# A change to a kernel

A Trainium2 kernel in raw Bass. Each change is traced through the code before it is run; then its result is given, and at the end why.

## The inputs

From the reference program:

~~~python
D_MODEL = 1024
BATCH = 1
SEQ = 512
DEPTH = 2
GRID_W = 64
CTX_LEN = 256
N_AB = (DEPTH + 1) // 2
N_C = DEPTH // 2
A_HEADS = 8
A_KV_HEADS = 2
A_HEAD_DIM = 64
A_WIDTH = A_HEADS * A_HEAD_DIM
A_KV_WIDTH = A_KV_HEADS * A_HEAD_DIM
WINDOW = 128
Q_BLOCK = WINDOW
ROPE_BASE = 10000.0
B_WIDTH = D_MODEL // 2
CONV_W = 3
AB_IN_WIDTH = 2 * A_WIDTH + 2 * A_KV_WIDTH + 4 * B_WIDTH
AB_OUT_WIDTH = A_WIDTH + B_WIDTH
C_HEADS = 8
C_KEY_DIM = 128
C_VAL_DIM = D_MODEL // C_HEADS
C_F_WIDTH = C_HEADS * C_KEY_DIM
C_I_WIDTH = C_HEADS * C_VAL_DIM
C_IN_WIDTH = 3 * C_F_WIDTH + 2 * C_I_WIDTH
CHUNK = 32
DEEPNORM_ALPHA = (2 * DEPTH) ** 0.25
DEEPNORM_BETA = (8 * DEPTH) ** -0.25
LN_EPS = 1e-5
RMS_EPS = 1e-6
N_EVEN = (DEPTH + 1) // 2
N_ODD = DEPTH // 2
HEAD_DIM = 64
ATT_HEADS = D_MODEL // (2 * HEAD_DIM)
ATT_WIDTH = ATT_HEADS * HEAD_DIM
ROPE_DIM = HEAD_DIM // 4
ROPE_THETA = 500000.0
DILATED_BRANCHES = ((128, 1), (512, 4), (2048, 16))
ATT_BLOCK = 128
NEG_INF = -1e30
def setup_inputs(seed=0):
    out = dict(first_inputs(seed))
    for name, value in second_inputs(seed + 1).items():
        if name != "x":
            out[name + "_2"] = value
    return out
def setup_inputs(seed=0):
    import zlib
    import numpy as np
    out = dict(_drawn_inputs(seed))
    spreads = {}
    factors = {'ctx': 3.771,
     'sink_ab': 64.0,
     'gnorm_c': 6.724,
     's5_a_re_2': 200.0,
     'rg_conv_b_2': 3.287,
     'rg_b_r_2': 62.602,
     'rg_b_i_2': 26.327,
     's5_a_im_2': 30.32,
     's5_log_dt_2': 36.08,
     's5_b_re_2': 42.248,
     's5_b_im_2': 40.176,
     's5_c_re_2': 41.632,
     's5_c_im_2': 40.872}
    for name, (base, spread) in spreads.items():
        noise = np.random.default_rng([zlib.crc32(name.encode()), seed]).standard_normal(out[name].shape)
        drawn = base * np.exp(spread * noise) if base else spread * noise
        out[name] = __import__('jax').numpy.asarray(drawn.astype(out[name].dtype))
    for name, factor in factors.items():
        out[name] = (out[name] * factor).astype(out[name].dtype)
    return out
~~~

## The kernel

This version passes the check below. Parts that the changes do not touch are left out, as marked.

~~~python
from contextlib import ExitStack
import numpy as np
import concourse.bass as bass
from concourse import mybir
F32 = mybir.dt.float32
U32 = mybir.dt.uint32
I32 = mybir.dt.int32
ALU = mybir.AluOpType
ACT = mybir.ActivationFunctionType
AX = mybir.AxisListType
P = 128
D = 1024
KD = D // P
L = 512
LC = 256
TL = L // P
TC = LC // P
LT = L + LC
HEADS = 8
DH = 64
# ... lines 21 to 24 left out
RMS_EPS = 1e-6
FFN = 2816
KF = FFN // P
WC = 256
WSLOTS = 3
HH = 2
# ... lines 31 to 37 left out
    at, out = 0, {}
# ... lines 39 to 99 left out
def program(nc, a, out, stop=99):
    lay, tw = table_layout()
    ctx = ExitStack()
    with ctx:
        sems = {}
        def sem(name):
            if name not in sems:
                sems[name] = ctx.enter_context(nc.semaphore(name))
            return sems[name]
# ... lines 109 to 115 left out
        def view(at, *dims, name="part"):
            made_views[0] += 1
            t = nc.alloc_sbuf_tensor_at(f"{name}{made_views[0]}", [P, *dims], F32, offset=base + 4 * at)
            return t[(slice(None),) * (1 + len(dims))]
        TAB = view(take_words(tw), tw, name="tables")
        def tab(name, lo=0, hi=None):
            s, e = lay[name]
            return TAB[:, s + lo:(e if hi is None else s + hi)]
        IDENT, ONES = tab("ident"), tab("ones")
        VEC = view(take_words(256), 256, name="vectors")
        MOD = view(take_words(96), 2, 24, 2, name="mods")
        SC = view(take_words(16), KD, 2, name="silu_cond")
        SM = view(take_words(512), 512, name="small")
# ... lines 129 to 133 left out
        X = view(x_at, 6, D, name="resid")
        ht_at = take_words(KD * LT)
        HT = view(ht_at, KD, LT, name="acts")
# ... lines 137 to 143 left out
        filled = sem("psum_filled")
        emptied = {"v": sem("dve_emptied"), "a": sem("act_emptied")}
        units, order, by_engine = {}, [], {"v": 0, "a": 0}
# ... lines 147 to 174 left out
        HSC = [view(at, TL * HH, P, name="h_scores") for at in (bc_at, w + 19456)]
        xc = x_at + 4 * D
        HS = view(xc, 5, HH, P, name="h_states")
# ... lines 178 to 197 stand in the diff
        EV = view(w + 4096, TL, AW, name="e_v")
        EU = view(w + 6144, 4, L, name="e_u")
# ... lines 200 to 207 left out
        CH, PAIRS, SC_ = 4, 16, 32
# ... lines 209 to 211 left out
        SHR = [view(w + 6144 + 512 * i, 4, P, name="s_hr") for i in range(2)]
        SHI = [view(w + 7168 + 512 * i, 4, P, name="s_hi") for i in range(2)]
        SBR, SBI = view(gt_at, 4, P, name="s_br"), view(gt_at + 512, 4, P, name="s_bi")
# ... lines 215 to 230 left out
        SPR = view(w + 20480, 32, 16, name="s_par")
        SD = view(w + 20992, 16, name="s_d")
        SROW = TAB[:, lv_at:lv_at + P]
# ... lines 234 to 240 stand in the diff
        X_SUM = lambda t: SM[:, 336 + t:337 + t]
        EPS_RMS, EPS_LN = SM[:, 348:349], SM[:, 349:350]
        POST_INV, PRE_INV = lambda t: SM[:, 340 + t:341 + t], lambda t: SM[:, 344 + t:345 + t]
        def parts(name, at, *dims):
            return nc.alloc_sbuf_tensor_at(name, [P, *dims], mybir.dt.float32r, offset=base + 4 * at)
        W_HI = parts("weights_hi", hi_at, 2, KD, WC)
# ... lines 247 to 254 stand in the diff
        X_LO = parts("input_lo", x_at + 4 * D + KD * L, KD, L)
        NT = view(w, KD, L, name="normed")
        HALVES = ((0, 6), (6, KF // 2))
        F_HI = [parts(f"hidden_hi{i}", w + 2 * i * L, 2, L) for i in range(6)]
        F_LO = [parts(f"hidden_lo{i}", w + (12 + 2 * i) * L, 2, L) for i in range(6)]
# ... lines 260 to 263 left out
        splits = []
# ... lines 265 to 271 left out
        def wide(v):
            return v.rearrange("p k (h n) -> p (k h n)", h=1).rearrange("p (k n) -> p k n", k=4)
# ... lines 274 to 289 left out
            def link(self, ins):
                ins.then_inc(self.sem, 1)
                self.n += 1
                self.eng.wait_ge(self.sem, self.n)
        def read_of(label):
            _, e, k = units[label]
            return emptied[e], k
        def product_filled(unit):
            return sem("products_filled"), products[unit] + 1
        def product_emptied(unit):
            return sem("products_emptied"), products[unit] + 1
        def product_bank(unit):
            return obank[products[unit] % 2]
        def fill_of(label):
            return filled, units[label][0] + 1
        def bank(label):
            return ring[units[label][0] % 3]
# ... lines 307 to 314 left out
        V_C, V_CC, V_BADA, V_CONV, V_NPRE, V_NFFN = 0, 8, 16, 64, 76, 92
# ... lines 316 to 335 left out
        for u, unit in enumerate(AB_UNITS):
# ... lines 337 to 378 left out
        def _(pe):
            def take(label, engine):
                n = len(order)
                if n >= 3:
                    e, k = units[order[n - 3]][1:]
                    pe.wait_ge(emptied[e], k)
                by_engine[engine] += 1
                units[label] = (n, engine, by_engine[engine])
                order.append(label)
                return ring[n % 3]
# ... lines 389 to 400 left out
            def gemm_f(name, wt, c0, n, ctx_on, eng, lat_on=True, pieces=None, lhs=None, rhs=HT):
# ... lines 402 to 411 left out
                if ctx_on:
                    ps = take(name + ".ctx", eng)
                    for m in range(mts):
                        for k in range(KD):
                            last = pe.matmul(ps[:, m * LC:(m + 1) * LC], lhs(wv, k, m), rhs[:, k, L:LT],
# ... lines 417 to 428 stand in the diff
                pe.wait_ge(hi_done, len(hi_list))
                pe.wait_ge(sem("w_lo"), len(splits))
                return w_hi, w_lo
            def tile_end(last, name, c, t):
                if t % 2:
                    last.then_inc(filled, 1)
# ... lines 435 to 453 stand in the diff
                            for k in ks:
# ... lines 455 to 461 stand in the diff
                            used_now(last)
                    used_with_unit()
            def first_split_f(name, pieces, eng, hi_ready, lo_ready):
                hi, lo = split_chunk(name, pieces, by="v")
                ps = take(name + ".lat", eng)
# ... lines 467 to 485 left out
            def split_f(name, pieces, eng, ctx_on, xh, xl, by="a", ready=None):
                hi, lo = split_chunk(name, pieces, by=by)
                for part, t0, n in ((".lat", 0, L), (".ctx", L, LC))[:2 if ctx_on else 1]:
                    ps = take(name + part, eng)
                    for m in range(2):
                        ms, o = slice(m * P, (m + 1) * P), ps[:, m * n:(m + 1) * n]
# ... lines 492 to 527 left out
            def turn_tiles(name, src, tiles, eng, at=None):
                for t in tiles:
                    ps = take(f"{name}{t}", eng)
                    for k in range(KD):
                        x = at(t, k) if at else src[:, t, k * P:(k + 1) * P]
                        last = pe.transpose(ps[:, k * P:(k + 1) * P], x, IDENT)
                    last.then_inc(filled, 1)
# ... lines 535 to 703 left out
            def product(unit):
                kind, key, part = unit
# ... lines 706 to 730 left out
            def levels(st, i):
                d = STEPS[st][1]
                pe.wait_ge(sem("hg_w"), 7 * st + i + 1)
                ps = take(f"lv{st}.{i}", "v")
                W = HW[(7 * st + i) % 2]
                for j in range(TL * HH):
                    c4, h = divmod(j, HH)
                    wt = W[:, h, c4 * P:(c4 + 1) * P]
# ... lines 739 to 741 left out
            def inside(hb):
                I_ = HI[hb % 2]
                pe.wait_ge(*read_of(f"lv{2 * hb + 1}.6"))
                ps = take(f"oo{hb}", "v")
                for j in range(TL * HH):
                    ch, h = divmod(j, HH)
# ... lines 748 to 753 stand in the diff
            for st, (hb, d) in enumerate(STEPS):
                b, q = st % 2, hb % 2
# ... lines 756 to 762 left out
                pe.wait_ge(*product_emptied(("q", hb, 1)))
# ... lines 764 to 782 left out
                for part, chs in enumerate((seq[0:4], seq[4:5])):
                    pe.wait_ge(*read_of(f"kt{st}.{part}"))
# ... lines 785 to 803 left out
                last.then_inc(filled, 1)
# ... lines 805 to 821 stand in the diff
            pe.wait_ge(*read_of("n1.3"))
            we = a["ev_w_in_2"][0]
            kt_at = lambda p: HT[:, p // 2, L + P * (p % 2):L + P * (p % 2) + P]
            def s5_turns(label, src, ps0, eng):
                ps = take(label, eng)
# ... lines 827 to 923 left out
            pe.wait_ge(*read_of("ev1.t0"))
# ... lines 925 to 931 stand in the diff
                norm_turns(n, N_DIAG)
                for what, half, c in ffn_steps():
                    c0, c1 = HALVES[half]
# ... lines 935 to 941 left out
                    eng = "v" if half else "a"
                    pair = [take(f"fm{l}{half}{c}.{g}", eng) for g in range(2)]
                    f0 = 0
# ... lines 945 to 951 stand in the diff
                        for t in range(TL):
                            o = pair[t // 2][:, t % 2 * 512:(t % 2 + 1) * 512]
                            ts = slice(t * P, (t + 1) * P)
                            for k in range(kt):
# ... lines 956 to 975 left out
            for nm, wt in (("r", a["rg_w_r_2"][0]), ("i", a["rg_w_i_2"][0])):
# ... lines 977 to 984 left out
                    last.then_inc(filled, 1)
# ... lines 986 to 992 stand in the diff
        @block.sync
        def _(sp):
            sp.dma_start(TAB[:, 0:TAB_FIRST], a["tables"][:, 0:TAB_FIRST]).then_inc(sem("tables_in"), 16)
            for c0, rows, n in ROWS:
                r = c0 % P
                sp.dma_start(VR[r:r + n, c0 // P, :], rows).then_inc(sem("rows_in"), 16)
            sp.dma_start(X[:, 0:TL, :], a["x"][0].rearrange("(t p) n -> p t n", p=P)).then_inc(sem("x_in"), 16)
            sp.dma_start(X[:, TL:6, :], a["ctx"][0].rearrange("(t p) n -> p t n", p=P)).then_inc(sem("x_in"), 16)
            for n, (pieces, kt) in enumerate(chunks):
                if n == 10:
                    sp.dma_start(TAB[:, TAB_FIRST:tw], a["tables"][:, TAB_FIRST:tw]).then_inc(sem("tables_in"), 16)
                if n >= WSLOTS:
                    sp.wait_ge(*released[n - WSLOTS])
                if n == mod_no[1, 3]:
                    sp.wait_ge(*fill_of("cg1.11"))
                    sp.dma_start(X[:, 0:TL, :], a["x"][0].rearrange("(t p) n -> p t n", p=P)).then_inc(sem("x_in"), 16)
                    sp.dma_start(X[:, TL:6, :], a["ctx"][0].rearrange("(t p) n -> p t n", p=P)).then_inc(sem("x_in"), 16)
                for c0, m, src in pieces:
                    slot = WR[:, n % WSLOTS]
                    sp.dma_start(wide(slot)[:, 0:m, :] if c0 is None else slot[:, 0:kt, c0:c0 + m], src).then_inc(wload[n % WSLOTS], 16)
        @block.scalar
        def _(act):
# ... lines 1015 to 1021 left out
            def hi_upto(name):
                while made["a"] <= split_no[name]:
                    i = made["a"]
                    made["a"] += 1
                    slot, kt, w_hi, loaded, count_, by, done, _ = splits[i]
                    if by == "v":
                        continue
                    act.wait_ge(loaded, count_)
                    if i >= 2:
                        act.wait_ge(*released[split_chunks[i - 2]])
                    act.activation(w_hi[:, 0:kt, :], WR[:, slot, 0:kt, :], ACT.Copy).then_inc(done, 1)
            def bcast_row(dst, src):
                return act.dma_start(dst, src.partition_broadcast(P))
# ... lines 1035 to 1134 left out
            def y_hi(qt):
                ts = slice(qt * P, (qt + 1) * P)
# ... lines 1137 to 1160 left out
            def ln_root(k, t0, t1):
                act.wait_ge(sem("ln_var"), k)
                act.activation(SM[:, 96 + t0:96 + t1], SM[:, 96 + t0:96 + t1], ACT.Sqrt).then_inc(sem("ln_root"), 1)
# ... lines 1164 to 1166 left out
            for t in (1, 3, 5):
                act.wait_ge(*fill_of(f"h1.{t}"))
                j = 0 if t < TL else 1
                for k in range(KD):
                    ins = act.activation(HT[:, k, t * P:(t + 1) * P], bank(f"h1.{t}")[:, k * P:(k + 1) * P], ACT.Identity,
                                         bias=MOD[:, 1, k, j:j + 1], scale=MOD[:, 1, 8 + k, j:j + 1])
# ... lines 1173 to 1179 stand in the diff
            def take_product(unit):
                kind, k, part = unit
                act.wait_ge(*product_filled(unit))
                ps = product_bank(unit)
                two = ps[:, :].rearrange("p (t c) -> p t c", t=2)
                if kind == "z" and part < 2:
                    ins = act.activation(HZ[k % 2][:, part, 0:L], ps[:, 0:L], ACT.Copy)
                elif kind == "z":
                    ins = act.activation(HZ[k % 2][:, :, L:LT], two, ACT.Copy)
                elif kind == "q":
                    ins = act.activation(HQ[k % 2][:, part, :], ps[:, 0:L], ACT.Silu)
# ... lines 1191 to 1197 stand in the diff
                t = HT_[st % 2]
                act.wait_ge(sem("hg_abs"), st + 1)
                link(act.activation(t[:, :, :], t[:, :, :], ACT.Exp, scale=-1.0))
                act.activation(t[:, :, :], t[:, :, :], ACT.Ln, bias=ONES[:, 0:1]).then_inc(sem("hg_ln"), 1)
            PL = [SM[:, 352 + 12 * b:364 + 12 * b].rearrange("p (h c) -> p h c", h=HH) for b in range(2)]
            def keys(st):
                if st >= 2:
                    act.wait_ge(sem("hg_w"), 7 * (st - 1))
                act.wait_ge(*product_emptied(("z", st, 2)))
                act.activation(HK[st % 2][:, :, :], HZ[st % 2][:, :, :], ACT.Sigmoid, scale=-1.0).then_inc(sem("hg_k"), 1)
            def state_factors(st):
# ... lines 1209 to 1211 left out
                if d:
                    act.wait_ge(sem("hg_excl"), STEPS[st][0] + 1)
                    act.activation(HZ[b][:, :, :], HP[b][:, :, :], ACT.Exp)
                act.wait_ge(sem("hg_k"), st + 1)
                for h in range(HH):
                    for c in range(TL if d else TL + TC):
                        cs = slice(c * P, (c + 1) * P)
                        last = act.activation((HT_ if d else HZ)[b][:, h, cs], HP[b][:, h, cs], ACT.Exp, scale=-1.0, bias=PL[b][:, h, c:c + 1])
                if d == 0:
                    last = act.activation(HT_[b][:, :, 0:L], HP[b][:, :, 0:L], ACT.Exp)
                last.then_inc(sem("hg_exps"), 1)
# ... lines 1223 to 1228 stand in the diff
            log1p_exp(0)
            for part in range(2):
                take_product(("q", 0, part))
            for part in range(3):
# ... lines 1233 to 1236 left out
            for st, (hb, d) in enumerate(STEPS):
                more = st + 1 < len(STEPS)
# ... lines 1239 to 1244 left out
                for part, n in enumerate((4 * HH, HH)):
                    act.wait_ge(*fill_of(f"kt{st}.{part}"))
                    act.activation(HKT[part][:, :, :], bank(f"kt{st}.{part}")[:, 0:n * P].rearrange("p (h c) -> p h c", h=n),
# ... lines 1248 to 1253 stand in the diff
                between(2)
                if more:
# ... lines 1256 to 1264 left out
                if more:
                    level_exp(7 * st + 7)
# ... lines 1267 to 1295 stand in the diff
            act.activation(pr(6), pr(6), ACT.Sin)
            act.activation(pr(7), pr(7), ACT.Sin).then_inc(sem("s5_sc"), 1)
            hi_upto("y11.1")
            if stop <= 2:
                return
            def square_part(i, c, t, src, junk):
                act.activation(junk[:, t, c * 512:(c + 1) * 512], src, ACT.Square, scale=INV_SQRT_D, accum_out=SUMS(t, c)).then_inc(sem("part_squares"), 1)
                if c:
                    act.wait_ge(sem("part_squares"), 8 * i + 4 + t + 1)
                    act.wait_ge(sem("first_sums"), i + 1)
                    act.activation(POST_INV(t), SUMS(t, 1), ACT.Sqrt, bias=SUMS(t, 0)).then_inc(sem("post_roots"), 1)
            def square_x(n, t, junk):
                act.wait_ge(sem(f"x{n + 1}_ready"), t + 1)
                act.activation(junk[:, t % junk.shape[1], :], X[:, t, :], ACT.Square, scale=INV_SQRT_D, accum_out=X_SUM(t)).then_inc(sem("x_squares"), 1)
                act.wait_ge(sem("x_squares"), 4 * (n - 1) + t + 1)
                act.activation(PRE_INV(t), X_SUM(t), ACT.Sqrt, bias=EPS_RMS).then_inc(sem("x_roots"), 1)
# ... lines 1312 to 1327 left out
            def s5_weights(k):
                act.wait_ge(*fill_of(f"sw{k}1"))
                act.activation(SWT[k][:, 8:16, :], bank(f"sw{k}1")[:, :].rearrange("p (j c) -> p j c", j=8),
                               ACT.Copy).then_inc(emptied["a"], 1)
# ... lines 1332 to 1456 left out
        def _(dve):
# ... lines 1458 to 1704 left out
                last.then_inc(sem("hg_w"), 1)
# ... lines 1706 to 1718 left out
            def level_scores(st, i):
                hb, d = STEPS[st]
# ... lines 1721 to 1748 left out
            def across(st):
                hb, d = STEPS[st]
                dve.wait_ge(*fill_of(f"oi{st}"))
# ... lines 1752 to 1757 left out
                dve.wait_ge(*read_of(f"oi{st}"))
            def inside(hb):
                dve.wait_ge(*fill_of(f"oo{hb}"))
                o = HO[:, :, hb * WC:(hb + 1) * WC]
                dve.scalar_tensor_tensor(out=o, in0=bank(f"oo{hb}")[:, :].rearrange("p (t c) -> p t c", t=TL), scalar=QS, in1=o,
# ... lines 1763 to 1770 stand in the diff
            for st, (hb, d) in enumerate(STEPS):
                more = st + 1 < len(STEPS)
# ... lines 1773 to 1784 left out
                if more:
                    abs_z(st + 1)
                level_operand(7 * st + 4)
# ... lines 1788 to 1815 stand in the diff
            def sine_args(ang, s_, c_, tmp, ready):
                link(dve.tensor_scalar(tmp, ang, 1.0 / TWO_PI, MAGIC, ALU.mult, ALU.add))
# ... lines 1818 to 1831 left out
            def s5_angles():
                dve.wait_ge(sem("s5_c_in"), 32)
                dve.wait_ge(*fill_of("cy3"))
                for k, sg in ((0, 1.0), (1, -1.0)):
# ... lines 1836 to 1845 stand in the diff
                sine_args(pr(4), pr(6), pr(7), pr(8), "s5_ang")
                dve.wait_ge(sem("s5_ang"), 1)
            def s5_weights():
                mul(pr(8), pr(0), pr(0))
                mul(pr(9), pr(1), pr(1))
                add(pr(8), pr(8), pr(9))
                link(dve.reciprocal(pr(8), pr(8)))
                dve.wait_ge(sem("s5_sc"), 1)
                mul(pr(9), pr(5), pr(7))
                link(dve.tensor_scalar(pr(9), pr(9), -1.0, None, ALU.add))
                mul(pr(10), pr(5), pr(6))
                mul(pr(11), pr(9), pr(0))
                mul(pr(12), pr(10), pr(1))
                add(pr(11), pr(11), pr(12))
                mul(pr(11), pr(11), pr(8))
                mul(pr(12), pr(10), pr(0))
                mul(pr(13), pr(9), pr(1))
                sub(pr(12), pr(12), pr(13))
                mul(pr(12), pr(12), pr(8))
                mul(pr(9), pr(5), pr(7))
            def s5_inputs():
                dve.wait_ge(sem("s5_b_in"), 32)
                wr, wi = (pr(k).unsqueeze(2).to_broadcast([P, 16, 16]) for k in (11, 12))
                mul(SQ[0], SBRAW[0], wr)
                mul(SQ[1], SBRAW[1], wi)
                sub(SQ[0], SQ[0], SQ[1])
                mul(SQ[1], SBRAW[0], wi)
                mul(SQ[2], SBRAW[1], wr)
                add(SQ[1], SQ[1], SQ[2])
                for k in range(2):
# ... lines 1876 to 1888 stand in the diff
                if t % 2:
                    ins.then_inc(emptied["v"], 1)
                    dve.wait_ge(*read_of(f"y1{c}.{t // 2}"))
# ... lines 1892 to 1906 left out
            def scaled_diag(n, t, diag):
                dve.wait_ge(sem("x_roots"), 4 * (n - 1) + t + 1)
                link(dve.reciprocal(PRE_INV(t), PRE_INV(t)))
                dve.tensor_scalar(diag[:, t, :], IDENT, PRE_INV(t), None, ALU.mult).then_inc(sem("norm_diag"), 1)
# ... lines 1911 to 1941 left out
            def mixer_norm(i, name, count, G, ahead, n, v0):
# ... lines 1943 to 1949 left out
                    updated(i, t, G)
                tile_norms(made, n, N_DIAG, NT, v0)
# ... lines 1952 to 1957 stand in the diff
                return
            def s5_turned_c():
# ... lines 1960 to 2096 left out
            def hi_upto(name):
                while made["v"] <= split_no[name]:
                    i = made["v"]
                    made["v"] += 1
                    slot, kt, w_hi, loaded, count_, by, done, _ = splits[i]
                    if by == "a":
                        continue
                    dve.wait_ge(loaded, count_)
                    dve.wait_ge(*released[split_chunks[i - 2]])
                    dve.tensor_copy(w_hi[:, 0:kt, :], WR[:, slot, 0:kt, :]).then_inc(done, 1)
# ... lines 2107 to 2213 left out
        def _(pool):
# ... lines 2215 to 2232 left out
            def lo_upto(name):
                while made["lo"] <= split_no[name]:
                    i = made["lo"]
                    slot, kt, w_hi = splits[i][:3]
                    pool.wait_ge(*splits[i][6:8])
                    pool.tensor_tensor(W_LO[slot][:, 0:kt, :], WR[:, slot, 0:kt, :], w_hi[:, 0:kt, :], ALU.subtract).then_inc(sem("w_lo"), 1)
                    made["lo"] += 1
            lo_upto("q0")
            for i in range(2 * KD):
                t0, t1 = ((0, L), (L, LT))[i // KD]
                pool.wait_ge(sem("h_hi"), i + 1)
                pool.tensor_tensor(H_LO[:, i % KD, t0:t1], HT[:, i % KD, t0:t1], H_HI[:, i % KD, t0:t1], ALU.subtract).then_inc(sem("h_lo"), 1)
            lo_upto("cg1")
            for qt in range(6):
                ts = slice(qt * P, (qt + 1) * P)
# ... lines 2248 to 2252 left out
                pool.tensor_tensor(Y_LO[:, :, ts], AY[:, :, ts], Y_HI[:, :, ts], ALU.subtract).then_inc(sem("y_lo"), 1)
            lo_upto("yc0.3")
            if stop >= 2:
                pool.wait_ge(sem("hg_sums"), 1)
                level_args(0)
                level_args(1)
                for st in range(len(STEPS)):
# ... lines 2260 to 2265 stand in the diff
                    if more:
                        level_args(7 * st + 7)
# ... lines 2268 to 2283 left out
            def s5_tables():
                link = pool_link
                def doubled(js, k):
                    n = 1 << k
                    lo, hi = slice(0, n), slice(n, 2 * n)
# ... lines 2289 to 2306 left out
            def x_lo_parts(index):
                for t in range(TL):
                    ts = slice(t * P, (t + 1) * P)
                    pool.wait_ge(sem("x_hi"), TL * index + t + 1)
                    pool.tensor_tensor(X_LO[:, :, ts], NT[:, :, ts], X_HI[:, :, ts], ALU.subtract).then_inc(sem("x_lo"), 1)
            def ffn(l):
# ... lines 2313 to 2319 left out
                at = 0
                for what, half, c in ffn_steps():
                    at += 2 if what == "pair" else 3
                    lo_upto(names[at])
                    if what == "pair":
# ... lines 2325 to 2327 left out
                        pool.tensor_tensor(F_LO[i][:, :, :], FSG[:, q % 2], F_HI[i][:, :, :], ALU.subtract).then_inc(sem("f_lo"), 1)
                    lo_upto(names[at + 1])
            def own_lo(name, dst, src, hi, n, cut):
                for i in range(n):
                    pool.wait_ge(sem(f"{name}_hi"), i + 1)
# ... lines 2333 to 2342 stand in the diff
                own_lo("ey", E_LO, EY, E_HI, TL, tile)
                lo_upto("em1.1")
# ... lines 2345 to 2355 left out
            for t in range(TL):
                pool.wait_ge(sem(f"x{last}_ready"), t + 1)
                pool.dma_start(out[0, t * P:(t + 1) * P, :], X[:, t, :]).then_inc(sem("out_written"), 16)
# ... lines 2359 to 2376 left out
~~~

## The check

Each version is built for the chip and then run in the instruction-level simulator with its race detector on. The run must end, and the outputs must be finite and agree with the reference within bounds. A version can fail by a data race, a semaphore race, a deadlock, NaN or inf, wrong values, a read of memory that it has not written, or a refusal by the build. The simulator fills memory that was never written with NaN and refuses most reads of bytes that still belong to an earlier tile. The race detector takes semaphore waits and drains, with what follows from them, as order. Queue order serves between TensorE's matmuls and transposes, except in the row-tile case below; on another engine it does not order a compute instruction's write after an earlier compute instruction's read, whatever the distance. It also counts as data races, when nothing orders them, two engines on one PSUM bank and 32-partition quadrant, reads included; two matmuls from different row tiles of one tiling mode into one bank and quadrant; and two Pool instructions in which different Q7 cores both read or both write the same 16 partitions, the cores being counted from each operand's start partition. A wait on an engine's compute instruction covers its earlier compute instructions. Most reads of SBUF or PSUM bytes last written under another tensor's name are refused, padding included.

## Change 1, to the kernel above

~~~diff
--- before.py
+++ after.py
@@ -178,20 +178,21 @@
         HKT = [view(gt_at + D, 4 * HH, P, name="h_kt"), view(xc + 1280, HH, P, name="h_kt")]
         HDG = view(bc_at + D, TL * HH, P, name="h_diag")
         HO = view(hi_at, TL, D, name="h_out")
-        CG = view(w, TL, D, name="c_gate")
+        CG = [view(at, TL, WC, name="c_gate") for at in (w + 14336, w + 16384, w, w + 1024)]
         HSQ = view(bc_at + D, TL, WC, name="h_sq")
-        CTMP = view(w + 16384, TL, WC, name="c_tmp")
-        GN = SM[:, 376:504]
+        GN = SM[:, 376:377]
         assert w + 20480 <= 53100, free
         STEPS = [(hb, d) for hb in range(HEADS // HH) for d in range(2)]
+        LAST = len(STEPS) - 1
+        G_UNITS = [("g", c, part) for c in range(4) for part in range(2)]
         products = {}
         def c_slots(st):
             hb, d = STEPS[st]
             units = [("z", st + 1, part) for part in range(3)] if st + 1 < len(STEPS) else []
             if hb + 1 < HEADS // HH:
                 units += [("iq"[d == 0], hb + 1, part) for part in range(2 if d == 0 else 3)]
-            elif d == 1:
-                units += [("g", c, part) for c in range(4) for part in range(2)]
+            else:
+                units += G_UNITS[3:] if d else G_UNITS[:3]
             return units + [None] * (8 - len(units))
         EQK = view(w, 8, L, name="e_qk")
         EY = HT[:, :, 0:L]
@@ -234,7 +235,7 @@
         SQ = [TAB[:, lv_at + P + 256 * i:lv_at + P + 256 * (i + 1)].rearrange("p (j c) -> p j c", j=16) for i in range(3)]
         assert w + 21008 <= 53100
         EG = view(w + TL * D, TL, D, name="e_weighted")
-        C_DIAG, N_DIAG = view(w + 8704, TL, P, name="c_diag"), view(w + 20480, TL, P, name="n_diag")
+        C_DIAG, N_DIAG = view(w + 19456, TL, P, name="c_diag"), view(w + 20480, TL, P, name="n_diag")
         INV_SQRT_D = 2.0 ** -5
         assert INV_SQRT_D ** 2 * D == 1.0
         SUMS = lambda t, c: SM[:, 328 + 4 * c + t:329 + 4 * c + t]
@@ -247,8 +248,10 @@
         W_LO = [parts(f"weights_lo{i}", wr_at + i * KD * WC, KD, WC) for i in range(WSLOTS)]
         H_HI, H_LO = parts("ab_in_hi", x_at, KD, LT), parts("ab_in_lo", ht_at, KD, LT)
         Y_HI, Y_LO = parts("ab_out_hi", ht_at, KD, LT), parts("ab_out_lo", w + 4608, KD, LT)
-        C_HI, C_LO = parts("c_out_hi", w + 4096, KD, L), parts("c_out_lo", w + 8192, KD, L)
-        CW_HI = parts("c_weights_hi", w + 12288, 2, KD, WC)
+        C_HI = parts("c_out_hi", w + 4096, KD, L)
+        C_LO = [parts(f"c_out_lo{hb}", at, HH, L) for hb, at in enumerate((w + 2048, w + 3072, w + 8192, w + 11264))]
+        Y1_HI = [parts(f"c_weights_hi{i}", at, KD, WC) for i, at in enumerate((xc, w + 12288, w + 9216))]
+        OWN_HI = {"y10.0": Y1_HI[0], "y10.1": Y1_HI[1], "y11.0": Y1_HI[2], "y11.1": Y1_HI[1]}
         E_HI, E_LO = parts("e_out_hi", w + 11264, KD, L), parts("e_out_lo", ht_at, KD, LT)
         R_HI, R_LO = parts("r_out_hi", x_at + 4 * D, KD, L), parts("r_out_lo", w, KD, L)
         X_HI = parts("input_hi", x_at + 4 * D, KD, L)
@@ -417,12 +420,12 @@
                                              start=k == 0, stop=k == KD - 1)
                     last.then_inc(filled, 1)
                 used_with_unit()
-            def split_chunk(name, pieces, kt=KD, hi=W_HI, by="a"):
+            def split_chunk(name, pieces, kt=KD, by="a"):
                 chunk(pieces, kt)
                 n = len(chunks) - 1
                 split_no[name] = len(splits)
                 split_chunks.append(n)
-                w_hi, w_lo = hi[:, len(splits) % 2], W_LO[n % WSLOTS]
+                w_hi, w_lo = OWN_HI[name] if name in OWN_HI else W_HI[:, len(splits) % 2], W_LO[n % WSLOTS]
                 hi_done, hi_list = hi_of[by]
                 hi_list.append(name)
                 splits.append((n % WSLOTS, kt, w_hi, wload[n % WSLOTS], wcount[n % WSLOTS], by, hi_done, len(hi_list)))
@@ -435,19 +438,21 @@
                 else:
                     tile_no[name, c, t] = 1 + len(tile_no)
                     last.then_inc(sem("tile_done"), 1)
-            def out_wide(name, wt, yh, yl, w_hi=W_HI, tiles_ready=None, rows_ready=None):
+            def out_wide(name, wt, yh, yl, tiles_ready=None, rows_ready=None, per=1, before=None):
                 for c in range(2):
                     pair = []
                     for ci in range(2):
                         rows = wt[ci * 512:(ci + 1) * 512, c * 512:(c + 1) * 512].rearrange("(k p) n -> p k n", p=P)
-                        hi, lo = (wide(v) for v in split_chunk(f"{name}{c}.{ci}", [(None, 4, rows)], KD, w_hi))
+                        hi, lo = (wide(v) for v in split_chunk(f"{name}{c}.{ci}", [(None, 4, rows)], KD))
                         by_rows = rows_ready and c == 0
                         for t, ks in ([(t, (k,)) for k in range(4) for t in range(TL)] if by_rows else
                                       [(t, range(4)) for t in range(TL)]):
                             if t % 2 == 0 and len(pair) == t // 2:
                                 pair.append(take(f"{name}{c}.{t // 2}", "v"))
                             if by_rows and t == 0:
-                                pe.wait_ge(rows_ready, 4 * ci + ks[0] + 1)
+                                if before and 4 * ci + ks[0] == before[0]:
+                                    before[1]()
+                                pe.wait_ge(rows_ready, (4 * ci + ks[0]) // per + 1)
                             if tiles_ready and c == 0 and ci == 0:
                                 pe.wait_ge(tiles_ready, t + 1)
                             o, ts = pair[t // 2][:, t % 2 * 512:(t % 2 + 1) * 512], slice(t * P, (t + 1) * P)
@@ -455,7 +460,7 @@
                                 y = 4 * ci + k
                                 pe.matmul(o, yh[:, y, ts], hi[:, k, :], start=y == 0, stop=False)
                                 pe.matmul(o, yh[:, y, ts], lo[:, k, :], start=False, stop=False)
-                                last = pe.matmul(o, yl[:, y, ts], hi[:, k, :], start=False, stop=y == KD - 1)
+                                last = pe.matmul(o, yl(y, ts), hi[:, k, :], start=False, stop=y == KD - 1)
                             if y == KD - 1:
                                 tile_end(last, name, c, t)
                         if ci == 0:
@@ -748,6 +753,19 @@
                     last = pe.matmul(ps[:, j * P:(j + 1) * P], HSC[hb % 2][:, j, :], I_[:, ch, h * P:(h + 1) * P],
                                      start=True, stop=True)
                 last.then_inc(filled, 1)
+            def s5_rows():
+                pe.wait_ge(sem("s5_rows_in"), 16 * (2 + CH))
+                pe.wait_ge(sem("s5_dt_rows"), 1)
+                ps = take("s5rows", "v")
+                pe.transpose(ps[:, 0:64], SROW[0:64, :], IDENT[0:64, 0:64]).then_inc(filled, 1)
+            def turn_heads(hb):
+                pe.wait_ge(sem("c_y"), hb + 1)
+                ps = take(f"cy{hb}", "v")
+                for j in range(HH):
+                    for t in range(TL):
+                        h = HH * hb + j
+                        last = pe.transpose(ps[:, j * L + t * P:j * L + (t + 1) * P], HO[:, t, h * P:(h + 1) * P], IDENT)
+                last.then_inc(filled, 1)
             for kind in "zqi":
                 for part in range(C_PARTS[kind]):
                     product((kind, 0, part))
@@ -805,17 +823,16 @@
                 for i in range(3, 7):
                     levels(st, i)
                     between(i)
+                    if st == LAST and i == 5:
+                        s5_rows()
+                        turn_heads(0)
+                    elif st == LAST and i == 6:
+                        turn_heads(1)
                 between(7)
             inside(HEADS // HH - 1)
-            for t in range(TL):
-                pe.wait_ge(sem("c_y"), t + 1)
-                turn_tiles("cy", HO, (t,), "a")
-            pe.wait_ge(sem("s5_rows_in"), 16 * (2 + CH))
-            pe.wait_ge(sem("s5_dt_rows"), 1)
-            ps = take("s5rows", "v")
-            pe.transpose(ps[:, 0:64], SROW[0:64, :], IDENT[0:64, 0:64]).then_inc(filled, 1)
-            pe.wait_ge(*read_of("cy3"))
-            out_wide("y1", a["w_out_c"][0], C_HI, C_LO, CW_HI, tiles_ready=sem("cy_lo"))
+            turn_heads(2)
+            out_wide("y1", a["w_out_c"][0], C_HI, lambda y, ts: C_LO[y // HH][:, y % HH, ts], rows_ready=sem("cy_lo"), per=HH,
+                     before=(6, lambda: turn_heads(3)))
             if stop <= 2:
                 return
             norm_turns(1, C_DIAG)
@@ -925,7 +942,7 @@
             attention("E", lambda h, qt: EQK[64 * (h % 2):64 * (h % 2) + 64, h // 2, qt * P:(qt + 1) * P],
                       lambda h, c0: EQK[64 * (h % 2):64 * (h % 2) + 64, 4 + h // 2, c0:c0 + P],
                       lambda h, vt: EV[:, vt, h * DH:(h + 1) * DH], EPB, EPT, EOT, glu)
-            out_wide("em", a["ev_w_out_2"][0], E_HI, E_LO, tiles_ready=sem("ey_lo"))
+            out_wide("em", a["ev_w_out_2"][0], E_HI, lambda y, ts: E_LO[:, y, ts], tiles_ready=sem("ey_lo"))
             if stop <= 3:
                 return
             def ffn(l, n):
@@ -945,7 +962,7 @@
                     for ci, kt in enumerate(DOWN[half]):
                         src = a["ffn_w_down_2"][l]
                         rows = src[(2 * c0 + f0) * P:(2 * c0 + f0 + kt) * P, c * 512:(c + 1) * 512].rearrange("(k p) n -> p k n", p=P)
-                        hi, lo = (wide(v) for v in split_chunk(f"fm{l}{half}{c}.{ci}", [(None, kt, rows)], 2 * kt, W_HI, "v"))
+                        hi, lo = (wide(v) for v in split_chunk(f"fm{l}{half}{c}.{ci}", [(None, kt, rows)], 2 * kt, "v"))
                         if c == 0:
                             pe.wait_ge(sem("f_hi"), l * (KF // 2) + c0 + (f0 + kt + 1) // 2)
                             pe.wait_ge(sem("f_lo"), l * (KF // 2) + c0 + (f0 + kt + 1) // 2)
@@ -986,7 +1003,7 @@
                 used_with_unit()
             for c in range(4):
                 split_f(f"rz{c}", cols(a["od_w_in_2"][0], D + c * WC), "a", False, X_HI, X_LO)
-            out_wide("om", a["od_w_out_2"][0], R_HI, R_LO, rows_ready=sem("rg_out_lo"))
+            out_wide("om", a["od_w_out_2"][0], R_HI, lambda y, ts: R_LO[:, y, ts], rows_ready=sem("rg_out_lo"))
             if stop <= 5:
                 return
             ffn(1, 4)
@@ -1173,7 +1190,7 @@
                 ins.then_inc(emptied["a"], 1)
             if stop <= 1:
                 return
-            bcast_row(GN, a["gnorm_c"][0]).then_inc(sem("gn_in"), 16)
+            act.dma_start(GN, a["gnorm_c"][0].rearrange("(p o) -> p o", o=1)).then_inc(sem("gn_in"), 16)
             act.wait_ge(*fill_of("gate1.0"))
             ps = bank("gate1.0")
             act.activation(GT[:, 0, :], ps[:, :], ACT.Copy).then_inc(emptied["a"], 1)
@@ -1191,7 +1208,9 @@
                 elif kind == "i":
                     ins = act.activation(HI[k % 2][:, 2 * part:2 * part + 2, :], two, ACT.Copy)
                 else:
-                    ins = act.activation(CG[:, 2 * part:2 * part + 2, k * WC:(k + 1) * WC], two, ACT.Silu)
+                    if unit == G_UNITS[0]:
+                        act.wait_ge(sem("hg_w"), 7 * (LAST - 1))
+                    ins = act.activation(CG[k][:, 2 * part:2 * part + 2, :], two, ACT.Silu)
                 ins.then_inc(sem("products_emptied"), 1)
             DEC = [SM[:, 128 + 12 * b:140 + 12 * b] for b in range(2)]
             def log1p_exp(st):
@@ -1223,6 +1242,21 @@
             def level_exp(g):
                 act.wait_ge(sem("hg_warg"), g + 1)
                 act.activation(HW[g % 2][:, :, :], HW[g % 2][:, :, :], ACT.Exp).then_inc(sem("hg_wexp"), 1)
+            def root(hbs, n):
+                ms = SM[:, 160:192].rearrange("p (t h) -> p t h", t=TL)[:, :, HH * hbs.start:HH * hbs.stop]
+                act.wait_ge(sem("c_ms"), n)
+                act.activation(ms, ms, ACT.Sqrt, scale=1.0 / P, bias=EPS_RMS).then_inc(sem("c_root"), 1)
+            def s5_row_loads():
+                act.wait_ge(*read_of(f"lv{LAST - 1}.6"))
+                act.dma_start(SM[32:48, 240:242], a["s5_log_dt_2"][0].rearrange("(j g) -> j g", g=2)).then_inc(sem("s5_dt_in"), 16)
+                act.dma_start(SROW[0:16, :], a["s5_a_re_2"][0].rearrange("(j g) p -> j (g p)", g=2)).then_inc(sem("s5_rows_in"), 16)
+                act.dma_start(SROW[16:32, :], a["s5_a_im_2"][0].rearrange("(j g) p -> j (g p)", g=2)).then_inc(sem("s5_rows_in"), 16)
+                for s in range(CH):
+                    act.dma_start(SROW[48:64, 32 * s:32 * s + 32], a["s5_d_2"][0].rearrange("(j g) c -> j (g c)", g=2)).then_inc(sem("s5_rows_in"), 16)
+            def heads_hi(hb):
+                act.wait_ge(*fill_of(f"cy{hb}"))
+                act.activation(C_HI[:, HH * hb:HH * hb + HH, :], bank(f"cy{hb}")[:, :].rearrange("p (j t) -> p j t", j=HH),
+                               ACT.Copy, scale=GN).then_inc(sem("cy_hi"), 1)
             for part in range(3):
                 take_product(("z", 0, part))
             keys(0)
@@ -1248,6 +1282,8 @@
                                    ACT.Copy).then_inc(emptied["a"], 1)
                 level_exp(7 * st + 2)
                 between(0)
+                if st == LAST:
+                    s5_row_loads()
                 level_exp(7 * st + 3)
                 between(1)
                 level_exp(7 * st + 4)
@@ -1267,29 +1303,26 @@
                     level_exp(7 * st + 8)
                 between(6)
                 between(7)
-            act.wait_ge(sem("c_ms"), 1)
-            act.activation(SM[:, 160:192], SM[:, 160:192], ACT.Sqrt).then_inc(sem("c_root"), 1)
-            act.dma_start(SM[32:48, 240:242], a["s5_log_dt_2"][0].rearrange("(j g) -> j g", g=2)).then_inc(sem("s5_dt_in"), 16)
-            act.dma_start(SROW[0:16, :], a["s5_a_re_2"][0].rearrange("(j g) p -> j (g p)", g=2)).then_inc(sem("s5_rows_in"), 16)
-            act.dma_start(SROW[16:32, :], a["s5_a_im_2"][0].rearrange("(j g) p -> j (g p)", g=2)).then_inc(sem("s5_rows_in"), 16)
-            for s in range(CH):
-                act.dma_start(SROW[48:64, 32 * s:32 * s + 32], a["s5_d_2"][0].rearrange("(j g) c -> j (g c)", g=2)).then_inc(sem("s5_rows_in"), 16)
+                if st == LAST - 1:
+                    root(range(0, 3), 1)
+            act.wait_ge(*fill_of(f"oi{LAST}"))
+            hi_upto("y10.0")
+            act.wait_ge(sem("gn_in"), 16)
+            heads_hi(0)
+            heads_hi(1)
+            hi_upto("y10.1")
+            heads_hi(2)
+            root(range(3, 4), 2)
             for k, nm in enumerate(("re", "im")):
                 act.dma_start(SCRAW[k], a[f"s5_c_{nm}_2"][0].rearrange("(i g) c p -> (g c) i p", i=4)).then_inc(sem("s5_c_in"), 16)
                 act.dma_start(SBRAW[k], a[f"s5_b_{nm}_2"][0].rearrange("(j g) p c -> (g p) j c", g=2)).then_inc(sem("s5_b_in"), 16)
             bcast_row(BC[:, 0, :], a["ln_g"][1]).then_inc(sem("bc_in"), 16)
             bcast_row(BC[:, 1, :], a["ln_b"][1]).then_inc(sem("bc_in"), 16)
-            hi_upto("y10.1")
-            for t in range(4):
-                act.wait_ge(*fill_of(f"cy{t}"))
-                ps = bank(f"cy{t}")
-                ts = slice(t * P, (t + 1) * P)
-                act.activation(HT[:, :, ts], ps[:, :].rearrange("p (k c) -> p k c", k=KD), ACT.Copy).then_inc(emptied["a"], 1)
-                act.wait_ge(*read_of(f"cy{t}"))
-                act.activation(C_HI[:, :, ts], HT[:, :, ts], ACT.Copy).then_inc(sem("cy_hi"), 1)
+            heads_hi(3)
             pr = lambda k: SPR[:, k, :]
             act.wait_ge(*read_of("s5rows"))
             act.activation(pr(2), pr(2), ACT.Exp).then_inc(sem("s5_dt"), 1)
+            hi_upto("y11.0")
             act.wait_ge(sem("s5_ang"), 1)
             act.activation(pr(5), pr(3), ACT.Exp)
             act.activation(pr(2), pr(3), ACT.Exp, scale=float(CH))
@@ -1763,8 +1796,36 @@
                                          op0=ALU.mult, op1=ALU.add).then_inc(emptied["v"], 1)
                 dve.wait_ge(*read_of(f"oo{hb}"))
                 link(dve.tensor_tensor(HSQ, o, o, ALU.mult))
-                link(dve.tensor_reduce(SM[:, 160:192].rearrange("p (t h) -> p t h", t=TL)[:, :, HH * hb:HH * hb + HH],
-                                       HSQ.rearrange("p t (h c) -> p t h c", h=HH), AX.X, ALU.add))
+                ins = dve.tensor_reduce(MS[:, :, HH * hb:HH * hb + HH], HSQ.rearrange("p t (h c) -> p t h c", h=HH), AX.X, ALU.add)
+                if hb < 2:
+                    link(ins)
+                else:
+                    ins.then_inc(sem("c_ms"), 1)
+            def s5_row_columns():
+                dve.wait_ge(*fill_of("s5rows"))
+                link(dve.tensor_copy(SPR[:, 0:3, :], bank("s5rows")[:, 0:48].rearrange("p (k j) -> p k j", k=3)))
+                dve.tensor_copy(SD, bank("s5rows")[:, 48:64]).then_inc(emptied["v"], 1)
+                dve.wait_ge(*read_of("s5rows"))
+            def normed_heads(hb):
+                if hb == 0 or hb == 3:
+                    dve.wait_ge(sem("c_root"), 2 if hb else 1)
+                    ms = MS[:, :, HH * hb:HH * (hb + 1 if hb else 3)]
+                    link(dve.reciprocal(ms, ms))
+                dve.wait_ge(*product_emptied(("g", hb, 1)))
+                for t in range(TL):
+                    for j in range(HH):
+                        h = HH * hb + j
+                        o = HO[:, t, h * P:(h + 1) * P]
+                        last = dve.scalar_tensor_tensor(out=o, in0=o, scalar=MS[:, t, h:h + 1], in1=CG[hb][:, t, j * P:(j + 1) * P],
+                                                        op0=ALU.mult, op1=ALU.mult)
+                last.then_inc(sem("c_y"), 1)
+            def heads_lo(hb):
+                dve.wait_ge(sem("cy_hi"), hb + 1)
+                dve.scalar_tensor_tensor(out=C_LO[hb][:, :, :], in0=bank(f"cy{hb}")[:, :].rearrange("p (j t) -> p j t", j=HH), scalar=GN,
+                                         in1=C_HI[:, HH * hb:HH * hb + HH, :], op0=ALU.mult, op1=ALU.subtract).then_inc(emptied["v"], 1)
+                dve.wait_ge(*read_of(f"cy{hb}"))
+                dve.engine_nop().then_inc(sem("cy_lo"), 1)
+            MS = SM[:, 160:192].rearrange("p (t h) -> p t h", t=TL)
             abs_z(0)
             log_f_and_sums(0)
             state_operands(0)
@@ -1788,28 +1849,31 @@
                 level_scores(st, 3)
                 if more:
                     log_f_and_sums(st + 1)
+                else:
+                    dve.wait_ge(sem("s5_dt_in"), 16)
+                    dve.tensor_copy(SROW[32:48, :].rearrange("j (g p) -> j g p", g=2),
+                                    SM[32:48, 240:242].unsqueeze(2).to_broadcast([16, 2, DH])).then_inc(sem("s5_dt_rows"), 1)
+                    normed_heads(0)
                 level_operand(7 * st + 5)
                 level_scores(st, 4)
+                if not more:
+                    normed_heads(1)
                 level_operand(7 * st + 6)
                 level_scores(st, 5)
                 if more:
                     state_operands(st + 1)
+                else:
+                    s5_row_columns()
+                    dve.wait_ge(sem("gn_in"), 16)
+                    heads_lo(0)
                 level_scores(st, 6)
+                if not more:
+                    heads_lo(1)
+                    normed_heads(2)
             inside(HEADS // HH - 1)
-            MS = SM[:, 160:192].rearrange("p (t h) -> p t h", t=4)
-            o3 = lambda t: HO[:, t, :].rearrange("p (h c) -> p h c", h=HEADS)
-            dve.tensor_scalar(SM[:, 160:192], SM[:, 160:192], 1.0 / P, RMS_EPS, ALU.mult, ALU.add).then_inc(sem("c_ms"), 1)
-            dve.wait_ge(sem("gn_in"), 16)
-            dve.wait_ge(*product_emptied(("g", 3, 1)))
-            g3 = lambda t: CG[:, t, :].rearrange("p (h c) -> p h c", h=HEADS)
-            for t in range(TL):
-                last = dve.tensor_tensor(g3(t), g3(t), GN.unsqueeze(1).to_broadcast([P, HEADS, P]), ALU.mult)
-            link(last)
-            dve.wait_ge(sem("c_root"), 1)
-            link(dve.reciprocal(SM[:, 160:192], SM[:, 160:192]))
-            for t in range(TL):
-                link(dve.tensor_tensor(o3(t), o3(t), MS[:, t, :].unsqueeze(2).to_broadcast([P, HEADS, P]), ALU.mult))
-                dve.tensor_tensor(HO[:, t, :], HO[:, t, :], CG[:, t, :], ALU.mult).then_inc(sem("c_y"), 1)
+            heads_lo(2)
+            normed_heads(3)
+            heads_lo(3)
             C1, C2 = 6.28125, 0.0019340515136718750
             C3 = TWO_PI - C1 - C2
             PI_ = 3.1415925
@@ -1836,10 +1900,6 @@
                     for gg in range(2):
                         ins = dve.tensor_scalar(SCEX[k][:, :, gg * DH:(gg + 1) * DH], SCRAW[k], colt(2 + gg), sg, ALU.mult, ALU.mult)
                 ins.then_inc(sem("s5_cexp"), 1)
-                dve.wait_ge(*fill_of("s5rows"))
-                link(dve.tensor_copy(SPR[:, 0:3, :], bank("s5rows")[:, 0:48].rearrange("p (k j) -> p k j", k=3)))
-                dve.tensor_copy(SD, bank("s5rows")[:, 48:64]).then_inc(emptied["v"], 1)
-                dve.wait_ge(*read_of("s5rows"))
                 dve.wait_ge(sem("s5_dt"), 1)
                 mul(pr(3), pr(0), pr(2))
                 mul(pr(4), pr(1), pr(2))
@@ -1876,13 +1936,8 @@
                     for gg in range(2):
                         ins = dve.tensor_scalar(SBB[k][:, :, gg * 16:(gg + 1) * 16], SQ[k], colt(4 + gg), None, ALU.mult)
                 ins.then_inc(sem("s5_bblk"), 1)
-            dve.wait_ge(sem("s5_dt_in"), 16)
-            dve.tensor_copy(SROW[32:48, :].rearrange("j (g p) -> j g p", g=2),
-                            SM[32:48, 240:242].unsqueeze(2).to_broadcast([16, 2, DH])).then_inc(sem("s5_dt_rows"), 1)
             s5_angles()
-            s5_weights()
-            s5_inputs()
-            Y_TMP = view(w + 16384, 2, 512, name="y_tmp")
+            Y_TMP = view(w + 18432, 2, 512, name="y_tmp")
             def y1_join(c, t):
                 dve.wait_ge(*tile_done("y1", c, t))
                 ins = dve.tensor_tensor(Y_TMP[:, t % 2, :], tile_bank("y1", c, t), GT[:, 0, c * 512:(c + 1) * 512], ALU.mult)
@@ -1952,6 +2007,8 @@
             for t in range(TL):
                 last = y1_join(0, t)
             link(last)
+            s5_weights()
+            s5_inputs()
             dve.wait_ge(sem("bc_in"), 64)
             tile_norms(y1_norm, 1, C_DIAG, HT, V_NPRE)
             if stop <= 2:
@@ -2260,6 +2317,8 @@
                     more = st + 1 < len(STEPS)
                     for i in range(2, 7):
                         level_args(7 * st + i)
+                    if st == LAST:
+                        lo_upto("y10.0")
                     if more:
                         exclusive(st + 1)
                         pool.wait_ge(sem("hg_sums"), st + 2)
@@ -2333,10 +2392,8 @@
                     pool.tensor_tensor(cut(dst, i), cut(src, i), cut(hi, i), ALU.subtract).then_inc(sem(f"{name}_lo"), 1)
             tile = lambda v, t: v[:, :, t * P:(t + 1) * P]
             if stop >= 2:
-                lo_upto("y10.1")
-                own_lo("cy", C_LO, HT, C_HI, TL, tile)
+                lo_upto("y11.1")
                 s5_powers()
-                lo_upto("y11.1")
                 s5_tables()
             if stop >= 3:
                 lo_upto("em0.1")
~~~

### Trace

1. The hunks, in order.
 - Layout: CG becomes four 1024-word tiles at w+14336, w+16384, w and w+1024. GN shrinks to [P,1]. C_DIAG moves to w+19456. `c_slots` gives three g units to the d=0 step of the last pair and five to LAST=7.
 - C_LO becomes four tiles. Y1_HI holds three weight tiles (xc, w+12288, w+9216), named through OWN_HI.
 - `split_chunk` and `out_wide` lose their hi argument. `out_wide` gains `per` and `before`, and yl becomes a function.
 - PE gains `s5_rows` and `turn_heads`. The tail takes s5rows and cy0 to cy3 in new places.
 - The em, fm and om calls adapt to the new signature.
 - ScalarE: GN load, a wait on hg_w before g0, `root`, `s5_row_loads`, `heads_hi`, reordered tail.
 - VectorE: c_ms increments, `s5_row_columns`, `normed_heads`, `heads_lo`, s5 work moved, Y_TMP at w+18432.
 - Pool: lo parts of y1 made earlier, `own_lo("cy")` removed.

2. Space in w, in words. CG[2] and CG[3] fill 0 to 2048. C_LO[0] and C_LO[1] fill 2048 to 4096, and C_HI 4096 to 8192. C_LO[2] ends at 9216, Y1_HI[2] at 11264, C_LO[3] at 12288, and Y1_HI[1] at 14336. CG[0] is 14336 to 15360 and CG[1] 16384 to 17408. Y_TMP is 18432 to 19456, and C_DIAG 19456 to 19968. These do not overlap. Y1_HI[0] takes 2048 words at xc, exactly residual tiles 4 and 5. There it overlays HS (1280 words) and HKT[1] (256 words), and ScalarE waits `fill_of(f"oi{LAST}")` before writing it. The homes of HW, HZ, HQ, HP and HK are in lines left out, so their overlap with the new tiles cannot be settled.

3. Operands. GN is loaded by a DMA of 128 words into 128 partitions. ScalarE takes it as a per-partition scale, and VectorE as a scalar; both wait gn_in 16. `heads_lo` has one PSUM tensor input and one SBUF input, which VectorE may have. Each `turn_heads` writes 2 x 4 x 128 = 1024 columns as eight transposes of 128, so none crosses a bank. The algebra holds: hi rounds gnorm*y, lo is gnorm*y minus hi. Since gnorm varies by column within a head, after the transpose it is per partition.

4. Can the new g products stall? Step 6 gives g units 0 to 2 after the i or q units of its list. hb+1 is 4 there, so the list is z7 parts 0 to 2 plus three g units, six in all. Step 7 carries five units in slots 0 to 4, and slots 5 to 7 are None. `between(7)` on ScalarE thus holds no product in step 7, and `heads_hi(0)` is not blocked by one. This closes.

5. Ring and counter order in step 7. PE takes for "v" run lv7.5, s5rows, cy0, lv7.6, cy1, oo3, cy2. VectorE empties `level_scores(st, 5)`, `s5_row_columns`, `heads_lo(0)`, `level_scores(st, 6)`, `heads_lo(1)`, `inside(3)`, `heads_lo(2)`. The two orders agree, so each `read_of` count matches its own unit. The filled counter agrees too, because each of these units increments it once, in take order.

6. Does cy3 keep this agreement? The call is `out_wide("y1", ..., rows_ready=sem("cy_lo"), per=HH, before=(6, lambda: turn_heads(3)))`. Let cy2 have order number n and "v" count K. The first row of c=0, ci=0 goes through t=0..3. At t=0 `pair` is empty, so `take("y10.0", "v")` gives (n+1, K+1). At t=2 the length is 1, so `take("y10.1", "v")` gives (n+2, K+2). Rows 0 to 3 wait cy_lo for 1, 1, 2, 2. Rows 4 and 5 wait for 3. At ci=1, k=2, t=0 the test `4 * ci + ks[0] == before[0]` is 6 == 6, and `turn_heads(3)` takes cy3 as (n+3, K+3). Its bank is free once cy2 is emptied, so PE does issue the transposes.

7. Filled at that point. After cy2 the value is n+1. The y1 accumulations increment filled only through `tile_end`, which runs under `if y == KD - 1`, row 7, and y10.0 and y10.1 have reached only row 5. The transposes of cy3 end in `last.then_inc(filled, 1)`, so filled becomes n+2. `fill_of("cy3")` is `filled, units[label][0] + 1`, which is n+4. ScalarE in `heads_hi(3)` runs `act.wait_ge(*fill_of(f"cy{hb}"))` and needs n+4.

8. Can anything else raise filled by two? Only the row-7 matmuls of y10.0 and y10.1 follow on PE. Immediately after `turn_heads(3)`, PE executes `pe.wait_ge(rows_ready, (4 * ci + ks[0]) // per + 1)`, 6 // 2 + 1 = 4 on cy_lo. Its fourth increment comes from `heads_lo(3)` after `dve.wait_ge(sem("cy_hi"), hb + 1)` = 4, and cy_hi 4 comes from `heads_hi(3)`. ScalarE waits for PE, PE waits for VectorE, VectorE waits for ScalarE. The cycle closes on every schedule.

9. A second stop lies behind it. `heads_lo(3)` raises emptied["v"] to K+1 and then waits `read_of("cy3")`, K+3, while the joins that supply the other two follow it in VectorE's own stream. So even with cy_hi present, VectorE would not get past that line.

10. Could the counts be renumbered somewhere? `take` is printed whole: it sets `units[label] = (n, engine, by_engine[engine])` in order of taking, and `fill_of` and `read_of` read it directly. The `tile_done` path for even t uses another semaphore and does not help.

11. Remaining places. Y1_HI[1] is reused by y11.1 after y10.1, and `hi_upto` waits the release of split i-2, which is y10.1. Pool's y1 lo parts wait their hi counts. `root` on head pairs 0 to 2 waits c_ms 1, given by `inside(2)`. The placement of `inside(2)` and the table bytes beneath SROW are in omitted lines, so any race there is only possible.

12. The forecast ranks the cy3 cycle first: it is certain on every schedule. The layout overlaps that remain open are unproven. The run should stop in the last head group of the y1 product.

Verdict before the run: it deadlocks (chance of passing: 3 in 100).

### Result

The version deadlocked.

~~~text
DeadlockException: Deadlock detected!
simulate(): machine quiescent with 57 timeline(s) still parked — deadlock:
  core 0 I-10920: parked on SemWait { wait: SyncWait { sync_type: semaphore, id: 100, ant_name: Some("psum_filled"), wait_mode: sem_ge_imm, wait_value: Some(343), wait_reg: None }, receive_overhead_ns: 0 }
  core 0 I-12189: parked on SemWait { wait: SyncWait { sync_type: semaphore, id: 100, ant_name: Some("psum_filled"), wait_mode: sem_ge_imm, wait_value: Some(343), wait_reg: None }, receive_overhead_ns: 8 }
  core 0 I-14502: parked on SemWait { wait: SyncWait { sync_type: semaphore, id: 173, ant_name: Some("cy_hi"), wait_mode: sem_ge_imm, wait_value: Some(4), wait_reg: None }, receive_overhead_ns: 7 }
  core 0 I-16256: parked on SemWait { wait: SyncWait { sync_type: semaphore, id: 107, ant_name: Some("w_hi_act"), wait_mode: sem_ge_imm, wait_value: Some(24), wait_reg: None }, receive_overhead_ns: 35 }
[cut]
~~~

## Trying a fix

Steps 6 to 9 found this fault. The `psum_filled` wait for 343 in I-12189 fits `heads_hi(3)`, and the `cy_hi` wait for 4 in I-14502 is `heads_lo(3)`. The list is cut. A repair must number cy3 before y10.0 and y10.1 while leaving its transposes at row 6.

~~~diff
--- before.py
+++ after.py
@@ -759,7 +759,8 @@
                 ps = take("s5rows", "v")
                 pe.transpose(ps[:, 0:64], SROW[0:64, :], IDENT[0:64, 0:64]).then_inc(filled, 1)
-            def turn_heads(hb):
+            def turn_heads(hb, ps=None):
                 pe.wait_ge(sem("c_y"), hb + 1)
-                ps = take(f"cy{hb}", "v")
+                if ps is None:
+                    ps = take(f"cy{hb}", "v")
                 for j in range(HH):
                     for t in range(TL):
@@ -832,6 +833,7 @@
             inside(HEADS // HH - 1)
             turn_heads(2)
+            cy3_bank = take("cy3", "v")
             out_wide("y1", a["w_out_c"][0], C_HI, lambda y, ts: C_LO[y // HH][:, y % HH, ts], rows_ready=sem("cy_lo"), per=HH,
-                     before=(6, lambda: turn_heads(3)))
+                     before=(6, lambda: turn_heads(3, cy3_bank)))
             if stop <= 2:
                 return
~~~

With cy2 numbered 339, cy3 becomes 340 and waits for 341, which its own transposes supply; y10.0 and y10.1 follow at 342 and 343. VectorE empties cy3 before the joins, so its count agrees too. The three units use distinct ring entries. Taking y10.1 now waits for cy2 to be emptied, which needs nothing later from PE. Hidden layout overlaps in the s5 part remain the main risk. Chance of passing: 66 in 100.

The patched version passed the check.

The run confirms that taking cy3 first ends the deadlock; the patched version was not run on a chip. This cures the fault and keeps the late transposes. It moves the ring's waits by one unit: `take("y10.1", "v")` now waits for cy2, not oo3, to be emptied. "A repair must number cy3 before y10.0 and y10.1" is too strong: semaphores of its own for cy3 would also serve, if both shared counters left cy3 out and the next unit in its bank waited for it. The figure 339 rests on reading 343 as cy3's wait.

## Why change 1 failed

The rule comes from the code: `take` gives a unit its place in both counters when it is called, and `fill_of` and `read_of` wait for that place. Before the change all cy units were taken, and PE waited `read_of("cy3")`, before `out_wide` took y10.0. Such waits could not be met on a chip either: the Trainium skill (Debugging Trainium Hangs) lists an unsatisfiable set of semaphore waits as a cause of hangs. The failing version on a chip: not run.

The trace in hindsight. Steps 6 to 8 decided it. The PE wait on `cy_lo` in step 8 is not among the printed lines of the result; it follows from the code.

Step 4 is false in "after the i or q units of its list": in step 6 the list holds only three z units before the three g units. Its total of six is right.

Step 9's second stop is real in the code, K+1 against K+3, and is absent from the patched version, where cy3 is K+1. Steps 2 and 11 left overlaps open on omitted lines; the patched version's clean run speaks to them.

To carry over. Where waits use one shared counter numbered at `take`, check any unit taken while earlier-taken units are still open: its wait also needs their increments, so see whether those can come without anything that this wait holds back.
